# A change to a kernel

A Trainium2 kernel in raw Bass. Each change is traced through the code before it is run; then its result is given, and at the end why.

## The inputs

From the reference program:

~~~python
D_MODEL = 2048
BATCH = 1
SEQ = 256
DEPTH = 1
HEAD_DIM = 128
LRU_BLOCKS = 6
LRU_BD = 128
LRU_W = LRU_BLOCKS * LRU_BD
LRU_C = 8.0
CONV_W = 4
SWA_HEADS = 6
SWA_W = SWA_HEADS * HEAD_DIM
DILATED_PATTERNS = ((128, 1), (512, 4), (2048, 16))
SB_HEADS = 4
SB_W = SB_HEADS * HEAD_DIM
MIX_W = LRU_W + SWA_W + SB_W
IN_W = 2 * LRU_W + 3 * SWA_W + 3 * SB_W
Q_BLOCK = 128
REL_BUCKETS = 32
REL_MAX_DIST = 2048
PEER_HEADS = 8
PEER_NKEYS = 128
PEER_EXPERTS = PEER_NKEYS * PEER_NKEYS
PEER_DQ = 256
PEER_TOPK = 16
TOK_BLOCK = 128
NEG_INF = -1e30
EPS = 1e-6
kernel_name = "hybrid_lru_dilated_stickbreak_peer_block"
_drawn_inputs = setup_inputs
def setup_inputs(seed: int = 0) -> dict:
    key = jax.random.key(seed)
    ks = jax.random.split(key, 24)
    D = D_MODEL
    f32 = jnp.float32
    def nrm(k, shape, s):
        return jax.random.normal(k, shape, f32) * s
    u = jax.random.uniform(ks[13], (DEPTH, LRU_W), f32, minval=0.9, maxval=0.999)
    sig = u ** (1.0 / LRU_C)
    lam = jnp.log(sig) - jnp.log1p(-sig)
    return {
        "x": nrm(ks[0], (BATCH, SEQ, D), 1.0),
        "c": nrm(ks[1], (BATCH, D), 1.0),
        "w_mod": nrm(ks[2], (DEPTH, D, 6 * D), 0.5 * D ** -0.5),
        "b_mod": nrm(ks[3], (DEPTH, 6 * D), 0.02),
        "norm_mix": 1.0 + nrm(ks[4], (DEPTH, D), 0.02),
        "norm_ffn": 1.0 + nrm(ks[5], (DEPTH, D), 0.02),
        "w_in": nrm(ks[6], (DEPTH, D, IN_W), D ** -0.5),
        "conv_w": nrm(ks[7], (DEPTH, CONV_W, LRU_W), CONV_W ** -0.5),
        "conv_b": nrm(ks[8], (DEPTH, LRU_W), 0.02),
        "lru_w_rec": nrm(ks[9], (DEPTH, LRU_BLOCKS, LRU_BD, LRU_BD), LRU_BD ** -0.5),
        "lru_b_rec": nrm(ks[10], (DEPTH, LRU_W), 0.02),
        "lru_w_in": nrm(ks[11], (DEPTH, LRU_BLOCKS, LRU_BD, LRU_BD), LRU_BD ** -0.5),
        "lru_b_in": nrm(ks[12], (DEPTH, LRU_W), 0.02),
        "lru_lambda": lam,
        "rel_bias": nrm(ks[14], (REL_BUCKETS, SWA_HEADS), 0.1),
        "gnorm_lru": 1.0 + nrm(ks[15], (DEPTH, LRU_W), 0.02),
        "gnorm_swa": 1.0 + nrm(ks[16], (DEPTH, SWA_W), 0.02),
        "gnorm_sb": 1.0 + nrm(ks[17], (DEPTH, SB_W), 0.02),
        "w_out": nrm(ks[18], (DEPTH, MIX_W, D), MIX_W ** -0.5),
        "peer_wq": nrm(ks[19], (DEPTH, D, PEER_HEADS * PEER_DQ), D ** -0.5),
        "peer_subkeys": nrm(ks[20], (DEPTH, PEER_HEADS, 2, PEER_NKEYS, PEER_DQ // 2), (PEER_DQ // 2) ** -0.5),
        "peer_u": nrm(ks[21], (DEPTH, PEER_EXPERTS, D), D ** -0.5),
        "peer_v": nrm(ks[22], (DEPTH, PEER_EXPERTS, D), 1.0),
        "final_norm": 1.0 + nrm(ks[23], (D,), 0.02),
    }
def setup_inputs(seed=0):
    import zlib
    import numpy as np
    out = dict(_drawn_inputs(seed))
    spreads = {}
    factors = {'norm_mix': 3.73,
     'conv_b': 2.819,
     'lru_b_rec': 31.574,
     'lru_b_in': 24.613,
     'rel_bias': 3.337,
     'gnorm_lru': 96.27,
     'gnorm_swa': 99.625,
     'gnorm_sb': 124.255,
     'final_norm': 23.201,
     'norm_ffn': 18.718}
    for name, (base, spread) in spreads.items():
        noise = np.random.default_rng([zlib.crc32(name.encode()), seed]).standard_normal(out[name].shape)
        drawn = base * np.exp(spread * noise) if base else spread * noise
        out[name] = jnp.asarray(drawn.astype(out[name].dtype))
    for name, factor in factors.items():
        out[name] = (out[name] * factor).astype(out[name].dtype)
    return out
~~~

## The kernel

This version passes the check below. Parts that the changes do not touch are left out, as marked.

~~~python
from contextlib import ExitStack
import concourse.bass as bass
import numpy as np
from concourse import mybir
P = 128
F32 = mybir.dt.float32
F32R = mybir.dt.float32r
I32 = mybir.dt.int32
U32 = mybir.dt.uint32
ALU = mybir.AluOpType
ACT = mybir.ActivationFunctionType
AX = mybir.AxisListType
T = 256
TT = T // P
D = 2048
KD = D // P
EPS = 1e-6
LRU_N, SWA_H, SB_H = 6, 6, 4
CONV_W = 4
LRU_C = 8.0
HEAD_SCALE = 128.0 ** -0.5
PATTERNS = ((128, 1), (512, 4), (2048, 16))
BUCKETS, MAX_DIST = 32, 2048
NEG_INF = -1e30
TAKEN = -3.0e38
PEER_H, TOPK = 8, 16
HC = 2 * PEER_H
NB = 128
XA, QC, KC, VC, QB, KB, VB, GA, NZ = 0, 6, 10, 14, 18, 24, 30, 36, 42
N_OUT = NZ
N_WQ = N_OUT + KD
N_U = N_WQ + KD
W_RING = 4
# ... lines 34 to 37 left out
M_ALL = M_G2 + KD
M_RING = 2
M_RING0 = 4
GB = 2
FIRST = 12
EARLY = 20
LAG = 24
NV = NB // GB
assert LAG % (4 * GB) == 0
TAILS = LAG // GB // 4
V_TAIL = NV - 4 * TAILS + 2
GT = 4
TQ = 4
TW = T // TQ
SPREADS = T // GT
HOT_RING = 4
PAR = {}
# ... lines 55 to 60 left out
N_PAR = _at
CST = {"ident": (0, P), "iota": (P, P)}
N_CST = 2 * P
MIX = {"after": (0, P), "strict": (P, T), "bar": (P + T, T), "times": (P + 2 * T, T)}
N_MIX = P + 3 * T
N_SHIFT = T + P
class Steps:
    def __init__(self, engine, sem):
        self.engine, self.sem, self.n = engine, sem, 0
    def did(self, ins):
        ins.then_inc(self.sem, 1)
        self.n += 1
        return self.n
    def settle(self, n=None):
        self.engine.wait_ge(self.sem, self.n if n is None else n)
def hybrid_block(nc, xT, par, cst, mixc, shifts, relb, wmod, wst, lruw, subk, vtab, rel_dram, gates_dram, res_dram, out):
    ctx = ExitStack()
    with ctx:
        def sem(name):
            return ctx.enter_context(nc.semaphore(name))
        base = (nc.sbuf_base + 31) // 32 * 32
        size = (nc.sbuf_usable_end - base) // 4 - 8
        ctx.enter_context(nc.sbuf_tensor("slab", [P, size], F32))
        def at(name, kb, shape, dt=F32):
            assert kb * 256 + int(np.prod(shape)) <= size, name
            return nc.alloc_sbuf_tensor_at(name, [P, *shape], dt, offset=base + int(kb * 1024))
        par_sb = at("par_sb", 0, [N_PAR])
        cst_sb = at("cst_sb", 1, [N_CST])
        ones = at("ones", 2, [P])
        small = at("small", 2.5, [256])
        modv = at("modv", 3.5, [6, KD])
        coef = at("coef", 4, [2, KD])
        ms = at("ms", 4.25, [3, T])
        rstd = at("rstd", 7.25, [3, T])
        picks = at("picks", 10.25, [3, T])
        wraw = at("wraw", 13.5, [W_RING, KD, P])
        wlo = at("wlo", 13.5, [W_RING, KD, P], F32R)
        hid = at("hid", 45.5, [KD, T])
        h_lo = at("h_lo", 45.5, [KD, T], F32R)
        h32 = at("h32", 157.5, [KD, T])
        x0 = at("x0", 157.5, [KD, T])
        squares0 = at("squares0", 61.5, [KD, T])
        mod_ring0 = at("mod_ring0", 77.5, [M_RING0, D])
        relw = at("relw", 109.5, [SWA_H, P])
        rel_rows = at("rel_rows", 112.5, [SWA_H, N_SHIFT])
        shifts_sb = at("shifts_sb", 127.5, [N_SHIFT])
        relb_sb = at("relb_sb", 130, [SWA_H])
        z = at("z", 61.5, [GA, T])
        cx = at("cx", 97.5, [LRU_N, T])
        rg = at("rg", 103.5, [LRU_N, T])
        ig = at("ig", 109.5, [LRU_N, T])
        th = at("th", 115.5, [LRU_N, T])
        vs = at("vs", 121.5, [TT, SWA_H + SB_H, P])
        relbias = at("relbias", 131.5, [SWA_H, T])
        mix_sb = at("mix_sb", 145.5, [N_MIX])
        mod_ring = at("mod_ring", 173.5, [M_RING, D])
        mod_acc = [at("mod_acc0", 137.5, [D]), at("mod_acc1", 205.5, [D])]
        lw = at("lw", 213.5, [2, LRU_N, P])
        zs0, zs1 = at("zs0", 97.5, [SB_H, T]), at("zs1", 101.5, [SB_H, P])
        e0, e1 = at("e0", 103.5, [SB_H, T]), at("e1", 107.5, [SB_H, P])
        sp0, sp1 = at("sp0", 109.5, [SB_H, T]), at("sp1", 113.5, [SB_H, P])
        yc = at("yc", 61.5 + QC, [SB_H, T])
        l1 = at("l1", 97.5, [SWA_H, T])
        l0 = at("l0", 109.5, [SWA_H, P])
        pt0 = at("pt0", 61.5 + QB, [SWA_H, T])
        pt1 = at("pt1", 61.5 + KB, [SWA_H, P])
        squares1 = at("squares1", 97.5, [KD, T])
        sq_ring = at("sq_ring", 61.5, [4, T])
        res = at("res", 189.5, [KD, T])
        h_hi = at("h_hi", 61.5, [KD, T], F32R)
        qry = at("qry", 213.5, [4, T])
        eqs = at("eqs", 205.5, [PEER_H, T])
        k = 77.5
        score = at("score", k, [TT, HC, P]); k += 16
        left = at("left", k, [TT, HC, P]); k += 16
        cand = at("cand", k, [PEER_H, T]); k += 8
        cleft = at("cleft", k, [PEER_H, T]); k += 8
        subk_sb = at("subk_sb", k, [HC, P]); k += 8
        top_v = at("top_v", k, [TT, HC, TOPK]); k += 2
        top_i = at("top_i", k, [TT, HC, TOPK], U32); k += 2
        top_f = at("top_f", k, [TT, HC, TOPK]); k += 2
        best_i = at("best_i", k, [PEER_H, TOPK], I32); k += 0.5
        half_i = at("half_i", k, [PEER_H, TOPK], I32); k += 0.5
        half_f = at("half_f", k, [PEER_H, TOPK]); k += 0.5
        pick_t = at("pick_t", k, [TT, 3, PEER_H, TOPK]); k += 3
        assert k <= 157.5
        gstage = at("gstage", 85.5, [2, NB, TW])
        hot_a = at("hot_a", 173.5, [HOT_RING, GT, P])
        hot_b = at("hot_b", 181.5, [HOT_RING, GT, P])
        whi = at("whi", 77.5, [W_RING, KD, P], F32R)
        vraw = at("vraw", 109.5, [2 * GB, D])
        vlo = at("vlo", 109.5, [2 * GB, D], F32R)
# ... lines 153 to 158 left out
        phi = at("phi", 189.5, [2, GB, T], F32R)
        act_u = at("act_u", 193.5, [LAG, T])
        y0 = at("y0", 141.5, [D])
        res2 = at("res2", 109.5, [KD, T])
        squares3 = at("squares3", 61.5, [KD, T])
        ps = ctx.enter_context(nc.psum_tensor("ps", [P, 8, 512], F32))
        def banks(b, *shape):
            n = int(np.prod(shape))
            flat = ps[:, b:b + (n + 511) // 512, :].rearrange("p a b -> p (a b)")[:, 0:n]
            names = "abcd"[:len(shape)]
            if len(shape) == 1:
                return flat
            return flat.rearrange(f"p ({' '.join(names)}) -> p {' '.join(names)}",
                                  **{names[i]: shape[i] for i in range(1, len(shape))})
        ps_w = [banks(0, T), banks(1, T)]
        ps_modcol = banks(7, 3, KD)
        ps_gates = banks(2, 2, LRU_N, T)
        ps_vt = [banks(2, 4, P), banks(3, 4, P), banks(4, 4, P)]
        ps_bz0, ps_bz1 = banks(4, SB_H, T), banks(6, SB_H, P)
        ps_bo = banks(2, SB_H, T)
        ps_l1, ps_l0 = banks(5, SWA_H, T), banks(3, SWA_H, P)
        ps_pt0, ps_pt1 = banks(3, SWA_H, P), banks(5, 2, SWA_H, P)
        ps_so = banks(2, SWA_H, T)
        ps_ssq = [banks(5, 2, T)[:, 0], banks(5, 2, T)[:, 1], banks(6, T)]
        ps_sc = [banks(2 + i, TT, P) for i in range(4)]
        ps_spread = [banks(4 + i, GT, P) for i in range(HOT_RING)]
        ps_y0 = [banks(2 + i, 512) for i in range(4)]
        ps_y1 = [banks(6, 512), banks(7, 512)]
        def pcol(name, i=0, n=None):
            a, w = PAR[name]
            return par_sb[:, a + i:a + i + (w - i if n is None else n)]
        def mixcol(name, i=0):
            a, w = MIX[name]
            return mix_sb[:, a + i:a + w]
        ident, iota = cst_sb[:, 0:P], cst_sb[:, P:2 * P]
        csil = small[:, 0:KD]
# ... lines 195 to 197 left out
        stat = small[:, 112:112 + 4 * 8]
        def tile_of(tensor, i):
            return tensor[:, bass.ds(i, 1)].rearrange("p o t -> p (o t)")
        s_par, s_cst, s_x, s_rel, s_lruw, s_subk = (sem(n) for n in (
            "par_loaded", "cst_loaded", "x_loaded", "rel_loaded", "lru_weights_loaded", "subkeys_loaded"))
# ... lines 203 to 216 left out
        s_modacc, s_modcol, s_modread = sem("mod_tiles_added"), sem("mod_columns"), sem("mod_columns_read")
        s_wmm, s_wev = sem("chunk_products"), sem("chunks_evacuated")
        s_conv, s_gate, s_sig, s_a = sem("conv_done"), sem("gates_in_psum"), sem("sigmoids"), sem("a_and_tanh")
        s_var, s_sqrt, s_gelu = sem("lru_scale_squared"), sem("lru_scale"), sem("gate_branch_done")
        s_vt, s_vev = sem("v_transposed"), sem("v_evacuated")
        s_sl, s_slr, s_sm, s_se, s_sp = (sem("swa_logits"), sem("swa_logits_read"), sem("swa_shifted"),
                                         sem("swa_exp"), sem("swa_probs"))
        s_spt, s_spe, s_so = sem("swa_probs_transposed"), sem("swa_probsT_ready"), sem("swa_out")
        s_bz, s_bzr, s_bln, s_bsp = sem("sb_scores"), sem("sb_scores_read"), sem("sb_log"), sem("sb_softplus")
        s_baf, s_bx, s_bex, s_bp, s_bo = (sem("sb_after"), sem("sb_exponent"), sem("sb_expd"), sem("sb_weights"),
                                          sem("sb_out"))
        s_ya, s_yb, s_yc, s_y = sem("ya_ready"), sem("yb_ready"), sem("yc_ready"), sem("y_normed")
        s_sqk = sem("x1_tiles_squared")
        s_sc, s_scr = sem("peer_scores"), sem("peer_scores_read")
        s_gx, s_ge, s_pk, s_pkt, s_pkr = (sem("gate_shifted"), sem("gate_exp"), sem("picks_ready"),
                                          sem("picks_transposed"), sem("picks_read"))
        s_hot, s_gmm, s_gev = sem("one_hots"), sem("gates_spread"), sem("gates_staged")
        s_gst = [sem(f"gates_stored{q}") for q in range(TQ)]
        s_hhi, s_h1, s_h2 = sem("h_hi_tiles"), sem("h1_tiles"), sem("h2_tiles")
        s_whi, s_wlo, s_vhi, s_vlo = sem("w_hi_ready"), sem("w_lo_ready"), sem("v_hi_ready"), sem("v_lo_ready")
        s_pm, s_phi, s_plo = sem("weights_ready"), sem("weights_hi_ready"), sem("weights_lo_ready")
        s_y0mm, s_vmm, s_yadd = sem("y0_group_products"), sem("y1_products"), sem("y1_added")
        s_y0e, s_yt, s_x2, s_o, s_st = (sem("y0_evacuated"), sem("y_transposed"), sem("x2_tiles"), sem("out_tiles"),
                                        sem("out_stored"))
        block = ctx.enter_context(nc.Block())
        def stretch(engine, n0, n1, body, per=4):
            if n1 - n0 >= 2 * per:
                assert (n1 - n0) % per == 0
                with engine.Fori(0, (n1 - n0) // per) as i:
                    for j in range(per):
                        body((n0 + j) % per, i * per + (n0 + j), i, n0 + j)
            else:
                for n in range(n0, n1):
                    body(n % per, n, 0, n)
        def turns(i, n, ring, per=4):
            return i * (per // ring) + (n // ring + 1)
        @block.sync
        def _(sp):
            sp.dma_start(par_sb[:], par).then_inc(s_par, 16)
            sp.dma_start(x0[:], xT).then_inc(s_x, 16)
            def load_mod0(slot, n):
                sp.dma_start(mod_ring0[:, slot], wmod[bass.ds(n, 1)].rearrange("o p n -> (o p) n")).then_inc(s_m0[slot], 16)
            def load_w(slot, n):
                sp.dma_start(wraw[:, slot], wst[bass.ds(n, 1)].rearrange("o p k c -> (o p) k c")).then_inc(s_w[slot], 16)
# ... lines 261 to 266 left out
            def next_mod0(j, n, i, k):
                sp.wait_ge(s_modacc, n - M_RING0 + 1)
                load_mod0(j, n)
# ... lines 270 to 272 left out
            def load_mod(j, n, i, k):
                if not (isinstance(n, int) and n < M_G1 + M_RING):
                    sp.wait_ge(s_modacc, n - M_RING + 1)
                sp.dma_start(mod_ring[:, k % 2], wmod[bass.ds(n, 1)].rearrange("o p n -> (o p) n")).then_inc(s_m[k % 2], 16)
            for n in range(M_G1, M_G1 + 4):
                load_mod(0, n, 0, n)
            stretch(sp, M_G1 + 4, M_C2 + 8, load_mod)
            sp.wait_ge(s_wmm, NZ)
            sp.dma_start(res[:], xT).then_inc(s_x, 16)
            stretch(sp, M_C2 + 8, M_G2 + 8, load_mod)
            sp.dma_start(subk_sb[:], subk).then_inc(s_subk, 16)
            sp.wait_ge(s_wev, N_WQ)
            sp.dma_start(res_dram, res[:]).then_inc(s_spill, 16)
            stretch(sp, M_G2 + 8, M_ALL, load_mod)
            def load_v(j, n):
                sp.dma_start(vraw[:, j], vtab[bass.ds(n, 1)].rearrange("o p d -> (o p) d")).then_inc(s_v[j], 16)
            def load_g(half, n):
                sp.dma_start(gring[:, half].rearrange("p q b t -> p q (b t)"),
                             gates_dram[:, :, bass.ds(n * GB, GB), :].rearrange("q a b t -> a q (b t)")).then_inc(s_g[half], 16)
            lead = LAG + W_RING
            for g in range(2):
                for n in range(N_U + LAG + g * GB, N_U + LAG + (g + 1) * GB):
                    sp.wait_ge(s_wmm, n - W_RING + 1)
                    load_w(n % W_RING, n)
                if g == 0:
# ... lines 298 to 302 left out
            def next_group(half, n):
                sp.wait_ge(s_pm, n - 1)
                load_g(half, n)
                sp.wait_ge(s_vmm, n * 4 - 4)
                for j in range(GB):
                    load_v(half * GB + j, n * GB + j)
            with sp.Fori(0, (NB - lead) // 4) as i:
                for g in range(2):
                    for j in range(GB):
                        n = N_U + lead + g * GB + j
                        sp.wait_ge(s_wmm, i * 4 + (n - W_RING + 1))
                        load_w(n % W_RING, i * 4 + n)
                    next_group(g, i * 2 + (2 + g))
            def load_tail(slot, n):
                sp.dma_start(wraw[:, slot].rearrange("p k c -> p (k c)"),
                             vtab[bass.ds(n, 1)].rearrange("o p d -> (o p) d")).then_inc(s_w[slot], 16)
            for g in range(2):
                for j in range(GB):
                    m = N_U + NB + g * GB + j
                    sp.wait_ge(s_wmm, m - W_RING + 1)
                    load_tail(m % W_RING, (V_TAIL + g) * GB + j)
                next_group(g, V_TAIL - 2 + g)
# ... lines 325 to 331 left out
                        load_v(g * GB + j, i * (4 * GB) + ((n + 4) * GB + j))
                for g in range(2):
                    n = V_TAIL + g
                    sp.wait_ge(s_pm, i * 4 + (n + 1))
                    load_g(g, i * 4 + (n + 2))
                    sp.wait_ge(s_vmm, i * 16 + (n + 1) * 4)
                    for j in range(GB):
                        load_tail((N_U + NB + g * GB + j) % W_RING, i * (4 * GB) + ((n + 4) * GB + j))
            for g in range(2):
                sp.wait_ge(s_pm, NV - 3 + g)
                load_g(g, NV - 2 + g)
        @block.tensor
        def _(pe):
            mm = nc.tensor.matmul
            flip = nc.tensor.transpose
            def three(dst, hi, lo, src_hi, src_lo, first, last):
                mm(dst, hi, src_hi, start=first, stop=False)
                mm(dst, hi, src_lo, start=False, stop=False)
                return mm(dst, lo, src_hi, start=False, stop=last)
            def chunk(j, n, i, k, src=hid, evac=True, between=None, tiles=None):
                if evac:
                    pe.wait_ge(s_wev, n - 1)
                pe.wait_ge(s_w[j], turns(i, k, W_RING) * 16)
                for kk in range(KD):
                    if tiles:
                        pe.wait_ge(tiles[0], kk + 1)
                    r = mm(ps_w[k % 2], wraw[:, j, kk, :], src[:, kk, :], start=(kk == 0), stop=(kk == KD - 1))
                    if kk == KD - 1:
                        r.then_inc(s_wmm, 1)
                    if between:
                        between(kk)
            def sum_squares(dst, sq, tiles):
                for i, kk in enumerate(tiles):
                    r = mm(dst, ones[:], sq[:, kk, :], start=(i == 0), stop=(i == len(tiles) - 1))
                r.then_inc(s_ssq, 1)
            pe.wait_ge(s_ones, 1)
            pe.wait_ge(s_sq, 1)
            sum_squares(banks(7, T), squares0, range(KD))
            pe.wait_ge(s_relw, 1)
            for h in range(SWA_H):
                r = mm(ps[:, h, 0:N_SHIFT], relw[0:BUCKETS, h, :], shifts_sb[0:BUCKETS, :], start=True, stop=True)
            r.then_inc(s_relps, 1)
            def mod_columns(col, acc, by_quarters=False):
                for kk in range(KD):
                    if by_quarters and kk % 4 == 0:
                        pe.wait_ge(*((s_modlast, kk // 4 + 1) if kk // 4 < 3 else (s_modacc, M_G1)))
                    r = mm(ps_modcol[:, col, kk:kk + 1], mod_acc[acc][:, kk * P:(kk + 1) * P], ones[:, 0:1],
                           start=True, stop=True)
                r.then_inc(s_modcol, 1)
            pe.wait_ge(s_ms, 1)
# ... lines 382 to 396 left out
            stretch(pe, 10, 18, chunk)
            def turn_values(first, rounds):
                for g, (z0, h0) in enumerate(rounds):
                    for i in range(4):
                        tt, h = first[g][i]
                        r = flip(ps_vt[g][:, i, :], z[:, z0 + h, tt * P:(tt + 1) * P], ident)
                    r.then_inc(s_vt, 1)
            pe.wait_ge(s_sig, 2)
            pe.wait_ge(s_wev, 18)
            for h in range(SB_H):
                mm(ps_bz0[:, h, :], z[:, KC + h, 0:P], z[:, QC + h, :], start=True, stop=True)
# ... lines 408 to 428 left out
            r.then_inc(s_bo, 1)
            pe.wait_ge(s_wev, 30)
            pe.wait_ge(s_bx, 2)
            pe.wait_ge(s_modread, 2)
# ... lines 433 to 439 left out
            stretch(pe, 30, 36, chunk)
            pe.wait_ge(s_wev, 36)
            pe.wait_ge(s_slr, 2)
            turn_values([[(0, h) for h in range(4)], [(0, 4), (0, 5), (1, 0), (1, 1)], [(1, h) for h in range(2, 6)]],
# ... lines 444 to 467 left out
            sum_squares(ps_ssq[1], squares1, range(6, 12))
            def x1_square(tile, n, first=False, last=False):
                pe.wait_ge(s_sqk, n)
                r = mm(ps_ssq[2], ones[:], sq_ring[:, tile % 4, :], start=first, stop=last, skip_group_check=True)
                return r
            def out_chunk(j, n, i, k):
                chunk(j, n, i, k, tiles=(s_y,) if k == N_OUT else None)
                if k > N_OUT:
                    r = x1_square((k - N_OUT - 1) % 4, n - N_OUT, first=(k == N_OUT + 1 and isinstance(n, int)))
                    r.then_inc(s_ssq, 1)
# ... lines 478 to 481 left out
            for n in range(N_OUT + 12, N_WQ):
# ... lines 483 to 485 left out
                out_chunk(n % 4, n, 0, n)
            x1_square(3, KD, last=True).then_inc(s_ssq, 1)
            pe.wait_ge(s_subk, 16)
            def scores(hc):
                pe.wait_ge(s_wev, N_WQ + hc + 1)
                if hc >= 4:
                    pe.wait_ge(s_scr, hc - 3)
                for tt in range(TT):
                    r = mm(ps_sc[hc % 4][:, tt, :], qry[:, hc % 4, tt * P:(tt + 1) * P], subk_sb[:, hc, :],
                           start=True, stop=True)
                r.then_inc(s_sc, 1)
# ... lines 497 to 500 left out
            def h2_chunk(j, n, i, k):
                chunk(j, n, i, k, src=h32)
# ... lines 503 to 514 left out
            pe.wait_ge(s_pkr, 2)
            def spread(r_, n, first=False):
                pe.wait_ge(s_hot, n + 1)
                if not first:
                    pe.wait_ge(s_gev, n - (HOT_RING - 1))
                for t in range(GT):
                    r = mm(ps_spread[r_][:, t, :], hot_a[:, r_, t, :], hot_b[:, r_, t, :], start=True, stop=True)
                r.then_inc(s_gmm, 1)
            per = SPREADS // (EARLY - FIRST)
            pe.wait_ge(s_modread, 5)
            def chunk_and_spreads(j, n, i, k):
                def between(kk):
                    if (kk + 1) % (KD // per) == 0:
                        m = (k - N_U - FIRST) * per + kk // (KD // per)
                        spread(m % HOT_RING, i * (4 * per) + m, first=(m < HOT_RING and isinstance(n, int)))
                chunk(j, n, i, k, src=h32, between=between)
            for n in range(N_U + FIRST, N_U + FIRST + 4):
                chunk_and_spreads(n % 4, n, 0, n)
            stretch(pe, N_U + FIRST + 4, N_U + EARLY, chunk_and_spreads)
            def u_block(j, n, i, k):
                if k == N_U + EARLY:
                    pe.wait_ge(s_h, KD)
                pe.wait_ge(s_wlo, n - (N_U + EARLY - 1))
                pe.wait_ge(s_wev, n - 1)
                for kk in range(KD):
                    r = three(ps_w[k % 2], whi[:, j, kk, :], wlo[:, j, kk, :], h_hi[:, kk, :], h_lo[:, kk, :],
                              kk == 0, kk == KD - 1)
                r.then_inc(s_wmm, 1)
            for n in range(N_U + EARLY, N_U + LAG):
                u_block(n % 4, n, 0, n)
            v_ring = [(vhi[b], vlo[:, b]) for b in range(2 * GB)]
            w_ring = [tuple(w[:, (N_U + NB + b) % W_RING].rearrange("p k c -> p (k c)") for w in (whi, wlo))
                      for b in range(W_RING)]
            def v_group(half_, n, split, blocks, first=False, last=False):
                pe.wait_ge(s_plo, n + 1)
                for j in range(GB):
                    pe.wait_ge(split[0], split[1] + (j + 1))
                    wh, wl = phi[:, half_, j, 0:P], plo[:, half_, j, 0:P]
                    for u in range(4):
                        vh, vl = (v[:, u * 512:(u + 1) * 512] for v in blocks[j])
                        mm(ps_y0[u], wh, vh, start=(first and j == 0), stop=False, skip_group_check=True)
                        mm(ps_y0[u], wh, vl, start=False, stop=False, skip_group_check=True)
                        r = mm(ps_y0[u], wl, vh, start=False, stop=(last and j == GB - 1), skip_group_check=True)
                if last:
                    r.then_inc(s_y0mm, 1)
                for u in range(4):
                    if not (first and u < 2):
                        pe.wait_ge(s_yadd, n * 4 + (u - 1))
                    for j in range(GB):
                        wh, wl = phi[:, half_, j, P:T], plo[:, half_, j, P:T]
                        vh, vl = (v[:, u * 512:(u + 1) * 512] for v in blocks[j])
                        mm(ps_y1[u % 2], wh, vh, start=(j == 0), stop=False)
                        mm(ps_y1[u % 2], wh, vl, start=False, stop=False)
                        r = mm(ps_y1[u % 2], wl, vh, start=False, stop=(j == GB - 1))
                    r.then_inc(s_vmm, 1)
            def from_v(g, n, m, **kw):
                v_group(g, n, (s_vlo, m * GB), v_ring[g * GB:g * GB + GB], **kw)
            def from_w(g, n, m, **kw):
                v_group(g, n, (s_wlo, m - (N_U + EARLY)), w_ring[g * GB:g * GB + GB], **kw)
# ... lines 574 to 579 left out
            with pe.Fori(1, loops) as i:
                for g in range(2):
# ... lines 582 to 584 left out
                    from_v(g, i * 2 + g, i * 2 + g)
            def turn(i, last=False):
                for g in range(2):
                    from_v(g, i * 4 + (V_TAIL - 2 + g), i * 2 + (V_TAIL - 2 + g))
                for g in range(2):
                    from_w(g, i * 4 + (V_TAIL + g), i * (2 * GB) + (N_U + NB + g * GB), last=(last and g == 1))
# ... lines 591 to 595 left out
            for kk in range(KD):
                if kk >= 4:
                    pe.wait_ge(s_x2, kk - 3)
                flip(banks(kk % 4, TT, P)[:, 0, :], y0[:, kk * P:(kk + 1) * P], ident)
                flip(banks(kk % 4, TT, P)[:, 1, :], yacc[:, kk * P:(kk + 1) * P], ident).then_inc(s_yt, 1)
            for kk in range(KD):
                pe.wait_ge(s_sqk, KD + kk + 1)
# ... lines 603 to 605 left out
        def _(act):
            A = nc.scalar.activation
# ... lines 608 to 615 left out
            def root(n, m):
                act.wait_ge(s_ms, n)
                A(ms[:, 0:m, :], ms[:, 0:m, :], ACT.Sqrt).then_inc(s_root, 1)
# ... lines 619 to 621 left out
            def load_w(slot, n):
                act.dma_start(wraw[:, slot], wst[bass.ds(n, 1)].rearrange("o p k c -> (o p) k c")).then_inc(s_w[slot], 16)
            def multiplied(j, n, i, k):
                act.wait_ge(s_wmm, n + 1)
                load_w(j, n + 4)
            act.wait_ge(s_modacc, M_G1 - 3)
# ... lines 628 to 633 left out
            def evac(j, n, i, k):
                multiplied(j, n, i, k)
                A(tile_of(z, n if k < GA else n - GA), ps_w[k % 2], ACT.Copy).then_inc(s_wev, 1)
            stretch(act, 0, 12, evac)
            for g, (dst, bias) in enumerate(((rg, "b_rec"), (ig, "b_in"))):
# ... lines 639 to 654 left out
            stretch(act, 16, 19, evac)
            def values(first, m):
                for g in range(m):
                    act.wait_ge(s_vt, first + g + 1)
                    if first == 0:
                        A(vs[:, g, SWA_H:], ps_vt[g], ACT.Copy).then_inc(s_vev, 1)
                    elif g == 0:
                        A(vs[:, 0, 0:4], ps_vt[0], ACT.Copy).then_inc(s_vev, 1)
                    elif g == 1:
                        own.did(A(vs[:, 0, 4:6], ps_vt[1][:, 0:2], ACT.Copy))
                        A(vs[:, 1, 0:2], ps_vt[1][:, 2:4], ACT.Copy).then_inc(s_vev, 1)
                    else:
                        A(vs[:, 1, 2:6], ps_vt[2], ACT.Copy).then_inc(s_vev, 1)
# ... lines 668 to 697 left out
            stretch(act, 41, 42, evac)
            act.wait_ge(s_wev, NZ)
            A(z[:, 0:LRU_N], z[:, 0:LRU_N], ACT.Gelu_apprx_tanh).then_inc(s_gelu, 1)
            act.wait_ge(s_yc, 1)
            A(squares1[:, 12:16], yc[:], ACT.Square).then_inc(s_sq, 1)
# ... lines 703 to 707 left out
            def square_tile(j, n, i, k):
                multiplied(j, n, i, k)
                act.wait_ge(s_wev, n + 1)
                if not (isinstance(n, int) and n < N_OUT + 4):
                    act.wait_ge(s_ssq, n - (N_OUT + 4) + 1 + 4)
                A(sq_ring[:, (k - N_OUT) % 4, :], tile_of(res, n - N_OUT), ACT.Square).then_inc(s_sqk, 1)
            for n in range(N_OUT, N_OUT + 4):
                square_tile(n % 4, n, 0, n)
# ... lines 716 to 720 left out
            for kk in range(KD):
                A(h_hi[:, kk, :], hid[:, kk, :], ACT.Identity, bias=modv[:, 3, kk:kk + 1]).then_inc(s_hhi, 1)
            def score_out(hc):
                act.wait_ge(s_sc, hc + 1)
                A(score[:, :, hc, :], ps_sc[hc % 4], ACT.Copy).then_inc(s_scr, 1)
            for hc in range(HC):
                multiplied((N_WQ + hc) % 4, N_WQ + hc, 0, N_WQ + hc)
                if hc >= 4:
                    act.wait_ge(s_sc, hc - 3)
                A(qry[:, hc % 4, :], ps_w[hc % 2], ACT.Copy).then_inc(s_wev, 1)
                if hc:
                    score_out(hc - 1)
            def gelu(n, k, b):
                act.wait_ge(s_wmm, n + 1)
                A(tile_of(act_u, b % LAG), ps_w[k % 2], ACT.Gelu_apprx_tanh).then_inc(s_wev, 1)
            def early_gelu(b):
                n = N_U + b
                multiplied(n % 4, n, 0, n)
                gelu(n, n, b)
# ... lines 740 to 751 left out
            def w_hi(j, n, i, k):
                act.wait_ge(s_w[j], turns(i, k, W_RING) * 16)
                A(whi[:, j], wraw[:, j], ACT.Copy).then_inc(s_whi, 1)
            per = SPREADS // (EARLY - FIRST)
            for q in range(TQ):
                if q >= 2:
# ... lines 758 to 764 left out
                              ps_spread[r_].rearrange("p t b -> p b t"), ACT.Copy).then_inc(s_gev, 1)
                    early_gelu(b)
                    if q == TQ - 1:
                        act.wait_ge(s_gst[2], 16)
                        w_hi((N_U + b + 2) % 4, N_U + b + 2, 0, N_U + b + 2)
                act.wait_ge(s_gev, (q + 1) * 2 * per)
                act.dma_start(gates_dram[q], gstage[:, q % 2]).then_inc(s_gst[q], 16)
            def v_hi(b, i, m):
                act.wait_ge(s_v[b], i * 16 + (m + 1) * 16)
                A(vhi[b], vraw[:, b], ACT.Copy).then_inc(s_vhi, 1)
            def p_hi(half_, n):
                act.wait_ge(s_pm, n + 1)
                A(phi[:, half_], praw[:, half_], ACT.Copy).then_inc(s_phi, 1)
            for n in range(N_U + EARLY + 2, N_U + LAG):
                w_hi(n % 4, n, 0, n)
            for b in range(EARLY, LAG):
                gelu(N_U + b, b, b)
                if b < EARLY + GB:
                    n = N_U + b + 4
                    w_hi(n % 4, n, 0, n)
            v_hi(0, 0, 0)
            v_hi(1, 0, 0)
            p_hi(0, 0)
            def ahead(g, i, u_next=True):
                n = i * 2 + g
                if u_next:
                    for j in range(GB):
                        k = N_U + LAG + GB + g * GB + j
                        w_hi(k % 4, 0, i, k)
                k = LAG + g * GB
                gelu(i * (2 * GB) + (N_U + k), k, i * (2 * GB) + k)
                for j in range(GB):
                    k = (g + 1) * GB + j
                    v_hi(k % 4, i, k // 4)
                p_hi(1 - g, n + 1)
                k = LAG + g * GB + 1
                gelu(i * (2 * GB) + (N_U + k), k, i * (2 * GB) + k)
            loops = (NB - LAG) // (2 * GB)
            with act.Fori(0, loops - 1) as i:
                for g in range(2):
                    ahead(g, i)
            ahead(0, loops - 1)
            ahead(1, loops - 1, u_next=False)
            def v_next(g, i, n, m):
                for j in range(GB):
                    v_hi(g * GB + j, i, m)
                p_hi(g, n)
            def w_next(g, i):
                for j in range(GB):
                    k = N_U + NB + g * GB + j
                    w_hi(k % 4, 0, i, k)
                p_hi(g, i * 4 + (V_TAIL + g))
            turn = V_TAIL // 2 - 1
            with act.Fori(0, TAILS - 1) as i:
                v_next(1, i, i * 4 + (V_TAIL - 1), turn)
                w_next(0, i)
                w_next(1, i)
                v_next(0, i, i * 4 + (V_TAIL + 2), turn + 1)
            v_next(1, 0, NV - 3, turn + TAILS - 1)
            w_next(0, TAILS - 1)
            w_next(1, TAILS - 1)
# ... lines 826 to 834 left out
        def _(dve):
            V = nc.vector
# ... lines 837 to 856 left out
            own.did(V.tensor_tensor(csil, csil, pcol("c"), ALU.mult)); own.settle()
            def add_mod(q, kk, tile, loaded, done, first):
                dve.wait_ge(*loaded)
                col = csil[:, kk:kk + 1] if isinstance(kk, int) else csil[:, bass.ds(kk, 1)]
                if first:
                    V.tensor_scalar(mod_acc[q][:], tile, col, None, ALU.mult).then_inc(s_modacc, 1)
                else:
                    dve.wait_ge(s_modacc, done)
                    V.scalar_tensor_tensor(mod_acc[q][:], tile, col, mod_acc[q][:], ALU.mult,
                                           ALU.add).then_inc(s_modacc, 1)
            def mod0(j, n, i, k):
                add_mod(k // KD, i * 4 + k % KD, mod_ring0[:, j], (s_m0[j], turns(i, k, M_RING0) * 16), n, k % KD == 0)
            def mod_one(j, n, i, k):
                part, kk = (k - M_G1) // KD, (k - M_G1) % KD
                add_mod(part % 2, i * 4 + kk, mod_ring[:, k % 2], (s_m[k % 2], i * 32 + ((k - M_G1) // 2 + 1) * 16), n,
                        kk == 0)
# ... lines 873 to 895 left out
            for u in range(4):
                sl = slice(u * 512, (u + 1) * 512)
                r = V.scalar_tensor_tensor(mod_acc[1][:, sl], mod_ring0[:, n % 4, sl], csil[:, KD - 1:KD],
                                           mod_acc[1][:, sl], ALU.mult, ALU.add)
                r.then_inc(s_modlast if u < 3 else s_modacc, 1)
            dve.wait_ge(s_modcol, 2)
            V.tensor_tensor(modv[:, 0, :], ps_modcol[:, 1, :], pcol("b_mod", 0, KD), ALU.add).then_inc(s_modread, 1)
            def h_lower(hi, shift, base):
                for kk in range(KD):
                    dve.wait_ge(s_hhi, base + kk + 1)
                    V.scalar_tensor_tensor(h_lo[:, kk, :], hid[:, kk, :], modv[:, shift, kk:kk + 1],
                                           hi[:, kk, :].bitcast(F32), ALU.add, ALU.subtract).then_inc(s_h, 1)
            dve.wait_ge(s_relt, 16)
            dve.wait_ge(s_cst, 32)
# ... lines 910 to 926 left out
            for n in range(M_G1, M_G1 + 4):
                mod_one(n % 4, n, 0, n)
            dve.wait_ge(s_wev, LRU_N)
            for n in range(LRU_N):
                own.did(V.tensor_scalar(cx[:, n, :], z[:, XA + n, :], pcol("conv_w", 3 * LRU_N + n, 1),
# ... lines 932 to 959 left out
            def strict(w):
                return mixcol("strict")[:, 0:w].unsqueeze(1).to_broadcast([P, SB_H, w])
# ... lines 962 to 977 left out
            def swa_shift(i, l, src, width):
                dve.wait_ge(s_sl, i + 1)
                V.scalar_tensor_tensor(l[:], src, HEAD_SCALE, relbias[:, :, T - width:T], ALU.mult,
                                       ALU.add).then_inc(s_slr, 1)
                dve.wait_ge(s_slr, i + 1)
                top = stat[:, 8 * i:8 * i + SWA_H]
                own.did(V.tensor_reduce(top, l[:], AX.X, ALU.max)); own.settle()
                V.tensor_tensor(l[:], l[:], top.unsqueeze(2).to_broadcast([P, SWA_H, width]),
                                ALU.subtract).then_inc(s_sm, 1)
            def swa_probs(i, l, width):
                dve.wait_ge(s_se, i + 1)
                times = mixcol("times", T - width).unsqueeze(1).to_broadcast([P, SWA_H, width])
                own.did(V.tensor_tensor(l[:], l[:], times, ALU.mult)); own.settle()
                tot = stat[:, 16 + 8 * i:16 + 8 * i + SWA_H]
                own.did(V.tensor_reduce(tot, l[:], AX.X, ALU.add)); own.settle()
                own.did(V.reciprocal(tot, tot)); own.settle()
                V.tensor_tensor(l[:], l[:], tot.unsqueeze(2).to_broadcast([P, SWA_H, width]), ALU.mult).then_inc(s_sp, 1)
# ... lines 995 to 1001 left out
            dve.wait_ge(s_gelu, 1)
            dve.wait_ge(s_wmm, NZ)
            V.tensor_tensor(hid[:, 0:LRU_N], th[:], z[:, 0:LRU_N], ALU.mult).then_inc(s_ya, 1)
            dve.wait_ge(s_so, 1)
# ... lines 1006 to 1008 left out
            def y_tiles(mixer):
                for kk in range(*((0, 6), (6, 12), (12, 16))[mixer]):
                    src = hid[:, kk, :] if kk < 12 else yc[:, kk - 12, :]
                    V.scalar_tensor_tensor(hid[:, kk, :], src, pcol("gnorm", kk, 1), rstd[:, mixer, :], ALU.mult,
                                           ALU.mult).then_inc(s_y, 1)
            mean_root([(ps_ssq[0], 768), (ps_ssq[1], 768), (ps_ssq[2], 512)], 4, 2, y_tiles)
            def x1_tile(j, n, i, k):
                dve.wait_ge(s_wmm, n + 1)
                if k == N_OUT:
                    dve.wait_ge(s_x, 32)
                x_ = tile_of(res, n - N_OUT)
                V.scalar_tensor_tensor(x_, ps_w[k % 2], modv[:, 2, bass.ds(n - N_OUT, 1)], x_, ALU.mult,
                                       ALU.add).then_inc(s_wev, 1)
                m = k - N_OUT + M_C2 + 8
                mod_one(m % 4, n + (M_C2 + 8 - N_OUT), i, m)
# ... lines 1024 to 1092 left out
            dve.wait_ge(s_pkr, 2)
            def one_hots(r_, n, first=False):
                if not first:
                    dve.wait_ge(s_gmm, n - (HOT_RING - 1))
                V.tensor_tensor(hot_a[:, r_], iota.unsqueeze(1).to_broadcast([P, GT, P]),
                                picks[:, 0, bass.ds(n * GT, GT)].unsqueeze(2).to_broadcast([P, GT, P]), ALU.is_equal)
                for t in range(GT):
                    b, g = (picks[:, i, bass.ds(n * GT + t, 1)] for i in (1, 2))
                    r = V.tensor_scalar(hot_b[:, r_, t, :], iota, b, g, ALU.is_equal, ALU.mult)
                r.then_inc(s_hot, 1)
            for n in range(HOT_RING):
                one_hots(n, n, True)
            with dve.Fori(1, SPREADS // HOT_RING) as i:
                for r_ in range(HOT_RING):
                    one_hots(r_, i * HOT_RING + r_)
            def w_lo(j, n):
                dve.wait_ge(s_whi, n - (N_U + EARLY - 1))
                V.tensor_tensor(wlo[:, j], wraw[:, j], whi[:, j].bitcast(F32), ALU.subtract).then_inc(s_wlo, 1)
            def v_lo(b, n):
                dve.wait_ge(s_vhi, n + 1)
                V.tensor_tensor(vlo[:, b], vraw[:, b], vhi[b].bitcast(F32), ALU.subtract).then_inc(s_vlo, 1)
            def p_mul(half_, n, first=False):
                dve.wait_ge(s_g[half_], (n - half_) * 8 + 16)
                for j in range(GB):
                    b = n * GB + j
                    r = V.tensor_tensor(praw[:, half_, j].rearrange("p (q t) -> p q t", q=TQ),
                                        tile_of(act_u, b % LAG).rearrange("p (q t) -> p q t", q=TQ),
                                        gring[:, half_, :, j, :], ALU.mult)
                r.then_inc(s_pm, 1)
            def p_lo(half_, n):
                dve.wait_ge(s_phi, n + 1)
                V.tensor_tensor(plo[:, half_], praw[:, half_], phi[:, half_].bitcast(F32),
                                ALU.subtract).then_inc(s_plo, 1)
            for n in range(N_U + EARLY, N_U + LAG):
                w_lo(n % 4, n)
            own.did(V.memset(yacc[:], 0.0)); own.settle()
            for n in range(N_U + LAG, N_U + LAG + GB):
                w_lo(n % 4, n)
            dve.wait_ge(s_wev, N_U + GB)
            p_mul(0, 0)
            v_lo(0, 0)
            v_lo(1, 1)
            p_lo(0, 0)
            def add_y(n):
                for u in range(4):
                    dve.wait_ge(s_vmm, n * 4 + (u + 1))
                    y_ = yacc[:, u * 512:(u + 1) * 512]
                    if not isinstance(n, int) or n:
                        dve.wait_ge(s_yadd, n * 4 + (u - 3))
                    V.tensor_tensor(y_, y_, ps_y1[u % 2], ALU.add).then_inc(s_yadd, 1)
            def ahead(g, i, u_next=True, v_next=True):
                n = i * 2 + g
                if u_next:
                    for j in range(GB):
                        k = N_U + LAG + GB + g * GB + j
                        w_lo(k % 4, i * (2 * GB) + k)
                if v_next:
                    p_mul(1 - g, n + 1)
                    for j in range(GB):
                        k = (g + 1) * GB + j
                        v_lo(k % 4, i * (2 * GB) + k)
                    p_lo(1 - g, n + 1)
                add_y(n)
            loops = (NB - LAG) // (2 * GB)
            ahead(0, 0)
            ahead(1, 0)
            with dve.Fori(1, loops - 1) as i:
                for g in range(2):
                    ahead(g, i)
            ahead(0, loops - 1)
            ahead(1, loops - 1, u_next=False)
            def v_next(g, n, m):
                p_mul(g, n)
                for j in range(GB):
                    v_lo(g * GB + j, m * GB + j)
                p_lo(g, n)
                add_y(n - 1)
            def w_next(g, n, m):
                p_mul(g, n)
                for j in range(GB):
                    w_lo((N_U + NB + g * GB + j) % 4, m + j)
                p_lo(g, n)
                add_y(n - 1)
            with dve.Fori(0, TAILS - 1) as i:
                v_next(1, i * 4 + (V_TAIL - 1), i * 2 + (V_TAIL - 1))
                for g in range(2):
                    w_next(g, i * 4 + (V_TAIL + g), i * 4 + (N_U + NB + g * GB))
                v_next(0, i * 4 + (V_TAIL + 2), i * 2 + V_TAIL)
            v_next(1, NV - 3, V_TAIL - 1 + 2 * (TAILS - 1))
            for g in range(2):
                w_next(g, NV - 2 + g, N_U + NB + 4 * (TAILS - 1) + g * GB)
# ... lines 1184 to 1194 left out
        def _(pool):
            def load_mod(j, n, i, k):
                if not (isinstance(n, int) and n < M_G1 + M_RING):
                    pool.wait_ge(s_modacc, n - M_RING + 1)
                pool.dma_start(mod_ring[:, k % 2], wmod[bass.ds(n, 1)].rearrange("o p n -> (o p) n")).then_inc(s_m[k % 2], 16)
            pool.wait_ge(s_relrow, 1)
            pool.dma_start(rel_dram.rearrange("h (p e) -> p h e", p=P), rel_rows[:]).then_inc(s_reld, 16)
            pool.wait_ge(s_reld, 16)
            pool.dma_start(relbias[:], rel_dram[:, P - 1:P - 1 + P * (N_SHIFT - 1)].rearrange(
                "h (p e) -> p h e", p=P)[:, :, 0:T]).then_inc(s_relt, 16)
            pool.wait_ge(s_spill, 16)
            pool.wait_ge(s_vmm, (NV - 2) * 4)
            pool.dma_start(res2[:], res_dram).then_inc(s_back, 16)
            for q in range(4):
                pool.wait_ge(s_o, 4 * q + 4)
                pool.dma_start(out[:, 4 * q:4 * q + 4], res2[:, 4 * q:4 * q + 4]).then_inc(s_st, 16)
            pool.wait_ge(s_st, 64)
def t5_bucket(dist):
    exact = BUCKETS // 2
    large = exact + (np.log(np.maximum(dist, 1) / exact) / np.log(MAX_DIST / exact) * (BUCKETS - exact)).astype(np.int32)
    return np.where(dist < exact, dist, np.minimum(large, BUCKETS - 1))
# ... lines 1216 to 1218 left out
    def put(name, value):
        a, w = CST[name] if name in CST else (N_CST + MIX[name][0], MIX[name][1])
        cst[:, a:a + w] = value
# ... lines 1222 to 1232 left out
def kernel(x, c, w_mod, b_mod, norm_mix, norm_ffn, w_in, conv_w, conv_b, lru_w_rec, lru_b_rec, lru_w_in, lru_b_in,
# ... lines 1234 to 1237 left out
    A = np.asarray
    def cols(v):
        return A(v).reshape(-1, P).T
# ... lines 1241 to 1244 left out
    def chunks(w):
        return A(w).reshape(KD, P, -1, P).transpose(2, 1, 0, 3)
# ... lines 1247 to 1266 left out
    aps = {k: nc.dram_tensor(k, v.shape, mybir.dt.from_np(v.dtype), kind="ExternalInput").ap() for k, v in arrays.items()}
    gates = nc.dram_tensor("gates_dram", (TQ, P, NB, TW), F32, kind="Internal").ap()
    rel = nc.dram_tensor("rel_dram", (SWA_H, P * N_SHIFT), F32, kind="Internal").ap()
    kept = nc.dram_tensor("x1_dram", (P, KD, T), F32, kind="Internal").ap()
    out = nc.dram_tensor("out", (P, KD, T), F32, kind="ExternalOutput").ap()
# ... lines 1272 to 1276 left out
~~~

## The check

Each version is built for the chip and then run in the instruction-level simulator with its race detector on. The run must end, and the outputs must be finite and agree with the reference within bounds. A version can fail by a data race, a semaphore race, a deadlock, NaN or inf, wrong values, a read of memory that it has not written, or a refusal by the build. The simulator fills memory that was never written with NaN and refuses most reads of bytes that still belong to an earlier tile.

## Change 1, to the kernel above

~~~diff
--- before.py
+++ after.py
@@ -96,7 +96,8 @@
         wraw = at("wraw", 13.5, [W_RING, KD, P])
         wlo = at("wlo", 13.5, [W_RING, KD, P], F32R)
         hid = at("hid", 45.5, [KD, T])
-        h_lo = at("h_lo", 45.5, [KD, T], F32R)
+        h_both = at("h_both", 45.5, [2, KD, T], F32R)
+        h_lo, h_hi = h_both[:, 0], h_both[:, 1]
         h32 = at("h32", 157.5, [KD, T])
         x0 = at("x0", 157.5, [KD, T])
         squares0 = at("squares0", 61.5, [KD, T])
@@ -127,7 +128,6 @@
         squares1 = at("squares1", 97.5, [KD, T])
         sq_ring = at("sq_ring", 61.5, [4, T])
         res = at("res", 189.5, [KD, T])
-        h_hi = at("h_hi", 61.5, [KD, T], F32R)
         qry = at("qry", 213.5, [4, T])
         eqs = at("eqs", 205.5, [PEER_H, T])
         k = 77.5
@@ -171,6 +171,7 @@
             return flat.rearrange(f"p ({' '.join(names)}) -> p {' '.join(names)}",
                                   **{names[i]: shape[i] for i in range(1, len(shape))})
         ps_w = [banks(0, T), banks(1, T)]
+        ps_u = [banks(0, 2, T), banks(1, 2, T)]
         ps_modcol = banks(7, 3, KD)
         ps_gates = banks(2, 2, LRU_N, T)
         ps_vt = [banks(2, 4, P), banks(3, 4, P), banks(4, 4, P)]
@@ -234,6 +235,7 @@
         s_gst = [sem(f"gates_stored{q}") for q in range(TQ)]
         s_hhi, s_h1, s_h2 = sem("h_hi_tiles"), sem("h1_tiles"), sem("h2_tiles")
         s_whi, s_wlo, s_vhi, s_vlo = sem("w_hi_ready"), sem("w_lo_ready"), sem("v_hi_ready"), sem("v_lo_ready")
+        s_usum, s_ugelu = sem("u_halves_added"), sem("u_gelus")
         s_pm, s_phi, s_plo = sem("weights_ready"), sem("weights_hi_ready"), sem("weights_lo_ready")
         s_y0mm, s_vmm, s_yadd = sem("y0_group_products"), sem("y1_products"), sem("y1_added")
         s_y0e, s_yt, s_x2, s_o, s_st = (sem("y0_evacuated"), sem("y_transposed"), sem("x2_tiles"), sem("out_tiles"),
@@ -344,10 +346,6 @@
         def _(pe):
             mm = nc.tensor.matmul
             flip = nc.tensor.transpose
-            def three(dst, hi, lo, src_hi, src_lo, first, last):
-                mm(dst, hi, src_hi, start=first, stop=False)
-                mm(dst, hi, src_lo, start=False, stop=False)
-                return mm(dst, lo, src_hi, start=False, stop=last)
             def chunk(j, n, i, k, src=hid, evac=True, between=None, tiles=None):
                 if evac:
                     pe.wait_ge(s_wev, n - 1)
@@ -535,10 +533,15 @@
                 if k == N_U + EARLY:
                     pe.wait_ge(s_h, KD)
                 pe.wait_ge(s_wlo, n - (N_U + EARLY - 1))
-                pe.wait_ge(s_wev, n - 1)
+                if isinstance(n, int) and n < N_U + EARLY + 2:
+                    pe.wait_ge(s_wev, n - 1)
+                else:
+                    pe.wait_ge(s_usum, n - (N_U + EARLY + 1))
                 for kk in range(KD):
-                    r = three(ps_w[k % 2], whi[:, j, kk, :], wlo[:, j, kk, :], h_hi[:, kk, :], h_lo[:, kk, :],
-                              kk == 0, kk == KD - 1)
+                    mm(ps_u[k % 2], whi[:, j, kk, :], h_both[:, :, kk, :], start=(kk == 0), stop=False,
+                       skip_group_check=True)
+                    r = mm(ps_u[k % 2][:, 1], wlo[:, j, kk, :], h_hi[:, kk, :], start=False, stop=(kk == KD - 1),
+                           skip_group_check=True)
                 r.then_inc(s_wmm, 1)
             for n in range(N_U + EARLY, N_U + LAG):
                 u_block(n % 4, n, 0, n)
@@ -777,8 +780,12 @@
                 A(phi[:, half_], praw[:, half_], ACT.Copy).then_inc(s_phi, 1)
             for n in range(N_U + EARLY + 2, N_U + LAG):
                 w_hi(n % 4, n, 0, n)
+            def late_gelu(b):
+                act.wait_ge(s_usum, b - (EARLY - 1))
+                u_ = tile_of(act_u, b % LAG)
+                A(u_, u_, ACT.Gelu_apprx_tanh).then_inc(s_ugelu, 1)
             for b in range(EARLY, LAG):
-                gelu(N_U + b, b, b)
+                late_gelu(b)
                 if b < EARLY + GB:
                     n = N_U + b + 4
                     w_hi(n % 4, n, 0, n)
@@ -791,14 +798,12 @@
                     for j in range(GB):
                         k = N_U + LAG + GB + g * GB + j
                         w_hi(k % 4, 0, i, k)
-                k = LAG + g * GB
-                gelu(i * (2 * GB) + (N_U + k), k, i * (2 * GB) + k)
+                late_gelu(i * (2 * GB) + (LAG + g * GB))
                 for j in range(GB):
                     k = (g + 1) * GB + j
                     v_hi(k % 4, i, k // 4)
                 p_hi(1 - g, n + 1)
-                k = LAG + g * GB + 1
-                gelu(i * (2 * GB) + (N_U + k), k, i * (2 * GB) + k)
+                late_gelu(i * (2 * GB) + (LAG + g * GB + 1))
             loops = (NB - LAG) // (2 * GB)
             with act.Fori(0, loops - 1) as i:
                 for g in range(2):
@@ -1123,13 +1128,21 @@
                 dve.wait_ge(s_phi, n + 1)
                 V.tensor_tensor(plo[:, half_], praw[:, half_], phi[:, half_].bitcast(F32),
                                 ALU.subtract).then_inc(s_plo, 1)
+            def u_sum(k, b):
+                dve.wait_ge(s_wmm, b + (N_U + 1))
+                V.tensor_reduce(tile_of(act_u, b % LAG), ps_u[k % 2].rearrange("p a t -> p t a"), AX.X,
+                                ALU.add).then_inc(s_usum, 1)
             for n in range(N_U + EARLY, N_U + LAG):
                 w_lo(n % 4, n)
             own.did(V.memset(yacc[:], 0.0)); own.settle()
-            for n in range(N_U + LAG, N_U + LAG + GB):
+            dve.wait_ge(s_wev, N_U + EARLY)
+            for j in range(GB):
+                u_sum(EARLY + j, EARLY + j)
+                n = N_U + LAG + j
                 w_lo(n % 4, n)
-            dve.wait_ge(s_wev, N_U + GB)
             p_mul(0, 0)
+            for b in range(EARLY + GB, LAG):
+                u_sum(b, b)
             v_lo(0, 0)
             v_lo(1, 1)
             p_lo(0, 0)
@@ -1148,10 +1161,15 @@
                         w_lo(k % 4, i * (2 * GB) + k)
                 if v_next:
                     p_mul(1 - g, n + 1)
+                k = LAG + g * GB
+                u_sum(k, i * (2 * GB) + k)
+                if v_next:
                     for j in range(GB):
                         k = (g + 1) * GB + j
                         v_lo(k % 4, i * (2 * GB) + k)
                     p_lo(1 - g, n + 1)
+                k = LAG + g * GB + 1
+                u_sum(k, i * (2 * GB) + k)
                 add_y(n)
             loops = (NB - LAG) // (2 * GB)
             ahead(0, 0)
~~~

### Trace

1. The hunks, in order.
- `h_both` at 45.5 KiB, shape [2, KD, T], F32R; `h_lo`, `h_hi` become its halves.
- The separate `h_hi` at 61.5 KiB goes.
- `ps_u`: banks 0 and 1 viewed as [2, T].
- New semaphores `s_usum`, `s_ugelu`.
- `three` is removed.
- `u_block`: waits on `s_wev` for two blocks, then on `s_usum`; two matmuls per `kk` into `ps_u`.
- ScalarE `late_gelu`: waits on `s_usum`, Gelu in place on `act_u`, increments `s_ugelu`; replaces `gelu` for b ≥ 20, in the prologue and in `ahead`.
- VectorE `u_sum`: reduces `ps_u` into `act_u`, increments `s_usum`; placed in the prologue and in `ahead`; the `s_wev` wait rises to `N_U + EARLY`.

Constants: N_OUT = 42, N_WQ = 58, N_U = 74, EARLY = 20, LAG = 24, GB = 2.

2. Layout. Each half is 16 × 256 × 4 B = 16 KiB: `h_lo` at 45.5 to 61.5, `h_hi` at 61.5 to 77.5, the same addresses as before. `h_hi` is written by the `ACT.Identity` loop and `h_lo` by `h_lower`, now both under `h_both`. `u_block` waits `s_h ≥ 16` at k = 94, and `h_lower` itself waits on `s_hhi`. No space is added.

3. The matmuls. The moving operand `h_both[:, :, kk, :]` is [128, 2, 256] with an outer step of 4096 elements, inside one partition row. The output is 512 fp32, exactly one bank. At kk = 0 `start=True` writes all 512 columns and sets their bits; the second matmul, without start, adds `wlo·h_hi` onto columns 256 to 511. The Trainium skill, "PSUM — Partial Sum Buffer", states that a matmul without `first_mm` adds where the bit is set. Half 0 holds whi·h_lo, half 1 holds whi·h_hi + wlo·h_hi: the three old terms. `tensor_reduce` has one PSUM input, view [P, 256, 2], output [P, 256] in SBUF, which is legal for VectorE.

4. Reuse of banks 0 and 1. n = 94 waits `s_wev ≥ 93`, n = 95 waits `s_wev ≥ 94`; the early Gelus end at n = 93 with `s_wev` = 94, so both waits are reachable. n = 96 waits `s_usum ≥ 96 − 95 = 1`, the sum of block b = 20 (n = 94, bank 0). n = 97 waits for 2 (bank 1). In general block b waits for `u_sum(b−2)`, same bank. `u_sum(b)` waits `s_wmm ≥ b + 75`, which is n + 1. Bank parity: `u_sum` uses b % 2, TensorE n % 2, and 74 is even. The banks are ordered both ways.

5. Is there a cycle in the prologue? VectorE: w_lo 94 to 97, `u_sum(20)`, w_lo(98), `u_sum(21)`, w_lo(99), `p_mul(0,0)`, `u_sum(22)`, `u_sum(23)`. ScalarE: `late_gelu(20)` (s_usum ≥ 1), w_hi(98), `late_gelu(21)` (≥ 2), w_hi(99), `late_gelu(22)`, `late_gelu(23)`, v_hi. w_lo(98) needs `s_whi ≥ 5`, from w_hi(98), after `late_gelu(20)`, after `u_sum(20)`, which precedes w_lo(98). w_lo(99) follows `u_sum(21)` likewise. `u_sum(22)` needs block 96, which needs only `s_usum ≥ 1` and `s_wlo ≥ 3`. Every wait is met by something earlier.

6. Cycle in `ahead`? n = 0: VectorE w_lo(100), w_lo(101), `p_mul(1,1)`, `u_sum(24)`, v_lo(2), v_lo(3), `p_lo`, `u_sum(25)`, `add_y(0)`. ScalarE: w_hi(100), w_hi(101), `late_gelu(24)` (≥ 5), v_hi, p_hi, `late_gelu(25)`. v_lo(2) needs v_hi(2), after `late_gelu(24)`, after `u_sum(24)`: in order. `u_sum(25)` precedes `add_y(0)`, so block 99 must not sit behind the `s_yadd` wait in `v_group(0)` (u = 2 waits `s_yadd ≥ 1`). The TensorE lines that place the u blocks against `from_v` are left out (574 to 579, 582 to 584). The printed ScalarE order gives no cycle. loops = 26; the last sum is b = 25·4 + 24 + 2 + 1 = 127, `s_usum` = 108, and `late_gelu(127)` waits 127 − 19 = 108. The counts agree.

7. `u_sum` overwriting a slot of `act_u` that `p_mul` reads. `u_sum(24)` writes slot 0, last read by `p_mul(0,0)` on VectorE. Between them stands `p_lo(0,0)`, which waits `s_phi ≥ 1`; p_hi(0,0) waited `s_pm ≥ 1`. In general `u_sum(24+2n)` writes the slots read by `p_mul(n)`, and `p_lo(n)` in the previous `ahead` waits on `s_phi ≥ n+1`, which carries the completion of `p_mul(n)`. The write after read is closed through `s_pm` and `s_phi`.

8. Who orders the Gelu's write before `p_mul` reads it? `s_ugelu` is incremented in `late_gelu` and no line of the diff waits on it. `p_mul` waits only on `s_g`. For b < 20, `dve.wait_ge(s_wev, N_U + EARLY)` covers all early Gelus. For late blocks a chain through other semaphores is needed. `p_mul(n+1)` reads b = 2n+2 and 2n+3. First late case: `p_mul(10)` in `ahead` n = 9 reads slots 20 and 21, written by `late_gelu(20)` and `(21)` in the prologue. VectorE has by then waited on `s_whi`, `s_vhi` and `s_phi` increments of ScalarE instructions issued long after those Gelus. Those increments mark the completion of the later instructions; ScalarE never waits on `s_ugelu` itself, so the Gelu's own completion enters no chain by a semaphore.

9. Did the old code carry that completion? Yes: `gelu` incremented `s_wev`, `u_block` waited `s_wev ≥ n − 1`, and TensorE's later `s_vmm` increments reached VectorE in `add_y`, and `s_wmm` reached the loads behind w_hi and w_lo. That explicit chain ordered the late Gelus up to b = 125 before `p_mul`. The change replaces the TensorE wait by `s_usum`, which is raised before the Gelu runs, so the chain is cut.

10. Does queue order restore it? The Trainium skill, "PSUM — Partial Sum Buffer", calls the ScalarE queue strict FIFO and states completion in program order only for matmuls. The Trainium skill, "VectorE: DVE Perf Modes", reports stale reads without a semaphore between consecutive instructions, including a ScalarE accumulator output. Completion order for ScalarE is therefore not established, and the kernel's habit of `act.wait_ge(s_wev, NZ)` on its own results treats it as absent. By semaphores, the write `A(u_, u_, ACT.Gelu_apprx_tanh)` to slot 20 and the read in `p_mul(0, 10)` are unordered.

11. The same gap for the next lap. `u_sum(44)` in `ahead` n = 10 writes slot 20, which `late_gelu(20)` read and wrote; again no wait on `s_ugelu`. This comes one `ahead` after the read of step 8. `late_gelu(b)` after `u_sum(b)` is ordered by `s_usum ≥ b − 19`.

12. Weighing. Layout, operand legality, PSUM flags, bank reuse and semaphore counts close. No deadlock follows from the printed lines. The fault met first is the read of `act_u` slots 20 and 21 by `p_mul` at group 10 against the in-place Gelu, whose only completion signal `s_ugelu` has no waiter. In time the Gelu finishes about nine groups earlier, so values would be right, and a detector that credits a later ScalarE increment with earlier ScalarE writes would let the version pass. The forecast is a data race on `act_u`, with a pass as the close alternative.

Verdict before the run: it fails with a data race (chance of passing: 42 in 100).

### Result

The version passed the check. It also gave the right result on a Trainium2 chip.

## Why change 1 passed

A near version read memory that it had not written, or went out of bounds:

~~~text
RuntimeError: Attempt to read data for sbuf tensor h_both_97 (id: 55) accessed memory that's potentially conflicting with
  - h_lo_61 (line 86, 
~~~

From that version to this one:

~~~diff
--- before.py
+++ after.py
@@ -97,5 +97,6 @@
         wlo = at("wlo", 13.5, [W_RING, KD, P], F32R)
         hid = at("hid", 45.5, [KD, T])
-        h_lo = at("h_lo", 45.5, [KD, T], F32R)
+        h_both = at("h_both", 45.5, [2, KD, T], F32R)
+        h_lo, h_hi = h_both[:, 0], h_both[:, 1]
         h32 = at("h32", 157.5, [KD, T])
         x0 = at("x0", 157.5, [KD, T])
@@ -128,6 +129,4 @@
         sq_ring = at("sq_ring", 61.5, [4, T])
         res = at("res", 189.5, [KD, T])
-        h_hi = at("h_hi", 61.5, [KD, T], F32R)
-        h_both = at("h_both", 45.5, [2, KD, T], F32R)
         qry = at("qry", 213.5, [4, T])
         eqs = at("eqs", 205.5, [PEER_H, T])
~~~

The first weak place is the name under which the two halves are written. The new matmul reads `h_both[:, :, kk, :]`. The line `h_lo, h_hi = h_both[:, 0], h_both[:, 1]` makes both halves views of that tensor, so `h_lower` and the `ACT.Identity` loop write the bytes as `h_both`, and `pe.wait_ge(s_h, KD)` orders the read. The near version kept `h_lo` and `h_hi` as separate tensors at 45.5 and 61.5 KiB and laid `h_both` over them. No printed line wrote under the new name, and the run refused the read of `h_both_97` as conflicting with `h_lo_61`. This rule comes from the message; the addresses were identical, so a chip would likely compute correctly (not run).

The second place is the in-place Gelu, whose `s_ugelu` has no printed waiter. `late_gelu(20)` is followed on ScalarE by `w_hi` of block 98, and `w_lo` waits `s_whi ≥ 5`; `late_gelu(21)` by block 99, `s_whi ≥ 6`. Both waits precede `p_mul(0, 10)` and `u_sum(44)` on VectorE. The detector likely counts an engine's later increment as covering its earlier writes. That is inferred from the code and the pass; the PSUM page cited in step 10 states only that ScalarE's queue is strict FIFO. The chip run gave right values, which does not prove completion order.

The trace in hindsight. Step 10 went wrong: "By semaphores, the write ... to slot 20 and the read in `p_mul(0, 10)` are unordered." Step 8 had found the chain through `s_whi`, `s_vhi` and `s_phi`, then assumed that each write needs a waiter on its own increment. The printed kernel relies on the opposite across engines: `one_hots` writes `hot_a` with no increment and signals `s_hot` on the last `hot_b` write; `p_mul` signals `s_pm` on its second write only. On ScalarE, the `g == 1` branch of `values` signals `s_vev` on the second of two copies; the first increments only the engine's own step semaphore.

The evidence cited was of another kind. `act.wait_ge(s_wev, NZ)` guards a read by ScalarE itself of its own last write, and the stale reads in the VectorE page are same-engine reads by the next instruction. Step 11's gap for the next lap was no fault either: those lines stand in the passing version, and the same `s_whi` waits precede `u_sum(44)`. Step 12's "fault met first" and its forecast of a data race rest on steps 10 and 11, and the run reported no such race. The counts of steps 4 to 7 recount correctly, and step 2 closed the naming risk.

To carry over. When a change reads two adjacent tensors through one new name, check that their writers now write views of that name. When an increment has no waiter, check whether the reading engine already waits on the increment of a later compute instruction of the writing engine, and whether the kernel uses that form elsewhere, before forecasting a detector race.
